# A change to a kernel

A Trainium2 kernel in Tile. Each change is traced through the code before it is run; then its result is given, and at the end why.

## The inputs

From the reference program:

~~~python
D_MODEL = 1024
BATCH = 1
SEQ = 512
DEPTH = 1
D_RNN = D_MODEL
RNN_HEADS = 8
RNN_HEAD_DIM = D_RNN // RNN_HEADS
RNN_CONV_WIDTH = 4
RGLRU_C = 8.0
D_CONV = D_MODEL
CONF_KERNEL = 31
D_FF = ((8 * D_MODEL // 3 + 127) // 128) * 128
N_BRANCH = 2
N_SUBLAYER = 3
FFN_RES_WEIGHT = 0.5
DEEPNORM_ALPHA = (2.0 * DEPTH) ** 0.25
DEEPNORM_BETA = (8.0 * DEPTH) ** -0.25
LN_EPS = 1e-5
IN_SPLITS = (D_RNN, 2 * D_RNN, 2 * D_RNN + 2 * D_CONV, 2 * D_RNN + 2 * D_CONV + D_MODEL)
D_IN = 2 * D_RNN + 2 * D_CONV + N_BRANCH * D_MODEL
_first_inputs = first_inputs
_narrow_inputs = first_inputs
CHUNK = 64
RMS_EPS = 1e-6
N_BRANCHES = 3
GLA_HEADS = 4
GLA_DK = 128
GLA_DV = 128
GLA_GATE_RANK = 16
GLA_GATE_NORM = 16.0
GLA_KEY_W = GLA_HEADS * GLA_DK
GLA_VAL_W = GLA_HEADS * GLA_DV
ATT_HEADS = 8
ATT_HD = 64
ATT_W = ATT_HEADS * ATT_HD
ATT_LEFT_CHUNKS = 8
REL_MAX = 256
REL_SIZE = REL_MAX + CHUNK
GDN_HEADS = 4
GDN_DK = 128
GDN_DV = 128
GDN_KEY_W = GDN_HEADS * GDN_DK
CONV_W = 4
def setup_inputs(seed=0):
    out = dict(first_inputs(seed))
    for name, value in second_inputs(seed + 1).items():
        if name != "x":
            out[name + "_2"] = value
    for name, value in third_inputs(seed + 2).items():
        if name != "x":
            out[name + "_3"] = value
    return out
def setup_inputs(seed=0):
    import zlib
    import numpy as np
    out = dict(_drawn_inputs(seed))
    spreads = {}
    factors = {}
    for name, (base, spread) in spreads.items():
        noise = np.random.default_rng([zlib.crc32(name.encode()), seed]).standard_normal(out[name].shape)
        drawn = base * np.exp(spread * noise) if base else spread * noise
        out[name] = __import__('jax').numpy.asarray(drawn.astype(out[name].dtype))
    for name, factor in factors.items():
        out[name] = (out[name] * factor).astype(out[name].dtype)
    return out
~~~

## The kernel

This version passes the check below. Parts that the changes do not touch are left out, as marked.

~~~python
import bisect
import heapq
from contextlib import ExitStack
import numpy as np
import concourse.bass as bass
from concourse import bacc as _bacc
from concourse import mybir
from concourse.bass_utils import run_bass_kernel_spmd
from concourse.tile import TileContext
F32 = mybir.dt.float32
F32R = mybir.dt.float32r
U8 = mybir.dt.uint8
AF = mybir.ActivationFunctionType
ALU = mybir.AluOpType
AXX = mybir.AxisListType.X
P = 128
T = 512
D = 1024
KD = D // P
NT = T // P
D_FF = 2816
ALPHA = 2.0 ** 0.25
NSLOT = 68
NF = 6
HG = 4
HT = 5
FULL = slice(0, T)
HALVES = (slice(0, T // 2), slice(T // 2, T))
WOFF = 4000
EOFF = 4500
CLAIM = ("sm", "acc")
SOFF = 2500
def _cols(a):
    return np.ascontiguousarray(np.asarray(a).reshape(-1, P).T)
PV = [
# ... lines 36 to 68 left out
PV_W = [8, 72, 8, 8, 8, 8, 8, 8, 32, 8, 8, 8, 8, 248, 8, 8, 8, 8, 4, 1, 48, 1, 8, 8, 8, 128, 32, 16, 8, 8, 16, 16]
PV_O = {}
_o = 0
for (_n, _), _w in zip(PV, PV_W):
    PV_O[_n] = (_o, _w)
    _o += _w
NPV = _o
CR = [
# ... lines 77 to 82 left out
CR_O = {}
# ... lines 84 to 87 left out
NCR = _o
# ... lines 89 to 103 left out
W_NAMES = [
# ... lines 105 to 110 left out
BLOCKED = {
# ... lines 112 to 117 left out
def blocked(w, cuts):
    keep = np.ones(w.shape[1], bool)
    for c0, n in cuts:
        keep[c0:c0 + n] = False
    w = w[:, keep]
    k, n = w.shape
    return np.ascontiguousarray(w.reshape(k // P, P, n // P, P).transpose(2, 1, 0, 3))
class Weights:
    def __init__(s, ap, cuts):
        s.ap, s.cuts = ap, cuts
    def get(s, r0, nk, c0, n=1):
        c = (c0 - sum(m for a, m in s.cuts if c0 >= a + m)) // P
        if n == 1:
            return s.ap[c, :, r0 // P:r0 // P + nk, :]
        return s.ap[c:c + n, :, r0 // P, :].rearrange("n p m -> p n m")
def prep(inp):
# ... lines 134 to 138 left out
    ga = np.repeat(i["gdn_a_log_2"].reshape(4), 4)
    db = np.tile(i["dt_bias_3"].reshape(32), 4)
    al = np.tile(i["a_log_3"].reshape(32), 4)
# ... lines 142 to 147 left out
    w2 = i["w_in_2"][0]
# ... lines 149 to 158 left out
    out["attb"] = np.ascontiguousarray(np.where(bad[None], np.float32(-1e30), bt))
    ws = i["w_spatial_3"][0]
    out["wsT"] = np.ascontiguousarray(ws.transpose(2, 0, 1))
    out["bsp"] = np.ascontiguousarray(np.broadcast_to(i["b_spatial_3"][0].reshape(1, -1), (P, 8 * P)))
    out["vng"] = np.ascontiguousarray(np.broadcast_to(i["v_norm_g_3"].reshape(1, -1), (P, D)))
    out["vnb"] = np.ascontiguousarray(np.broadcast_to(i["v_norm_b_3"].reshape(1, -1), (P, D)))
    out["cst"], out["m8"], out["rst"] = _consts()
    return out
class VA:
    __slots__ = ("t", "chain", "shape", "reg")
    def __init__(s, t, chain, shape, reg=(0, 1, 2, 3)):
        s.t, s.chain, s.shape, s.reg = t, chain, tuple(shape), reg
    def __getitem__(s, ix):
        full = ix if isinstance(ix, tuple) else (ix,)
        sh = []
        for d, n in enumerate(s.shape):
            if d < len(full):
                if isinstance(full[d], slice):
                    sh.append(len(range(*full[d].indices(n))))
            else:
                sh.append(n)
        reg = s.reg
        if len(reg) == 4 and len(full) > 1 and not s.t.psum:
            if isinstance(full[1], int):
                a, b = full[1], full[1] + 1
            else:
                a, b, _ = full[1].indices(s.shape[1])
            if len(s.shape) == 2 or s.shape[1] == 4:
                n = s.shape[1]
                reg = tuple(range(a * 4 // n, (b * 4 - 1) // n + 1))
        return VA(s.t, s.chain + ((0, ix, None),), sh, reg)
    def rearrange(s, pat, **kw):
        lhs, rhs = [q.split() for q in pat.replace("(", " ( ").replace(")", " ) ").split("->")]
        size, d, grp = dict(kw), 0, None
        for tok in lhs:
            if tok == "(":
                grp = []
            elif tok == ")":
                n = s.shape[d]
                for g in grp:
                    n //= size.get(g, 1)
                for g in grp:
                    size.setdefault(g, n)
                grp, d = None, d + 1
            elif grp is not None:
                grp.append(tok)
            else:
                size[tok] = s.shape[d]
                d += 1
        sh, grp = [], None
        for tok in rhs:
            if tok == "(":
                grp = 1
            elif tok == ")":
                sh.append(grp)
                grp = None
            elif grp is not None:
                grp *= size[tok]
            else:
                sh.append(size[tok])
        return VA(s.t, s.chain + ((1, pat, kw),), sh, s.reg)
    def bitcast(s, dt):
        return VA(s.t, s.chain + ((2, dt, None),), s.shape, s.reg)
    def unsqueeze(s, d):
        return VA(s.t, s.chain + ((3, d, None),), s.shape[:d] + (1,) + s.shape[d:], s.reg)
    def to_broadcast(s, sh):
        return VA(s.t, s.chain + ((4, list(sh), None),), sh, s.reg)
# ... lines 226 to 240 left out
    def cols(s):
        n = 1
        for d in s.shape[1:]:
            n *= d
        return n
class VT:
    __slots__ = ("make", "slot", "real", "writer", "readers", "left", "psum", "dt", "live", "name", "queue")
    def __init__(s, make, slot, psum, dt, name=""):
        s.make, s.slot, s.psum, s.dt, s.name = make, slot, psum, dt, name
        s.real, s.left, s.live = None, 0, False
        s.writer, s.readers = [None] * 4, [[], [], [], []]
        s.queue = []
class Op:
    __slots__ = ("i", "eng", "fn", "a", "kw", "cost", "lat", "prio", "deps", "succ", "wait", "tiles", "start", "func", "t0", "parked", "ins", "outs")
TABLES = [
    ("exp", {AF.Exp, AF.Tanh}),
    ("sigmoid", {AF.Sigmoid, AF.Tanh}),
    ("lnexp", {AF.Ln, AF.Exp}),
    ("sqrt", {AF.Sqrt}),
    ("gelu", {AF.Gelu}),
    ("gelut", {AF.Gelu_apprx_tanh}),
    ("silu", {AF.Silu}),
    ("ars", {AF.Abs_reciprocal_sqrt}),
]
ANYTAB = {AF.Copy, AF.Identity, AF.Square, AF.Relu, AF.Abs}
TEMP = {
    "att_b": 2, "att_p": 2, "att_pt": 5, "gdn_al": 4, "gdn_r": 5, "gdn_sq": 7, "gla_e": 2, "gla_a": 5,
    "junk": 3, "gla_S": 3, "gla_kt": 3, "gla_st": 5, "gla_kh": 5, "rq": 5, "lnq": 5, "lnt": 1, "sg": 4,
    "ada": 7, "ada0": 16, "adaps": 4, "adaacc": 2, "thi": 2, "tlo": 3, "h": 2, "u": 2, "ssd_row": 2, "ssd_e": 2,
    "ssd_er": 2, "ssd_cb": 3, "ssd_bt": 2, "w8": 4, "w0": 6, "w0p": 12,
}
LAT = {("PE", "PE"): 0, ("DVE", "DVE"): 127, ("ACT", "ACT"): 143, ("PE", "DVE"): 200, ("PE", "ACT"): 200,
       ("DVE", "PE"): 260, ("ACT", "PE"): 260}
RESERVE = 7
AHEAD = 7
NEAR = 400
class Rec:
    def __init__(s, k, eng, obj):
        s.k, s.eng, s.obj = k, eng, obj
    def __getattr__(s, name):
        fn = getattr(s.obj, name)
        return lambda *a, **kw: s.k.record(s.eng, name, fn, a, kw)
class Pri:
    def __init__(s, k, off):
        s.k, s.off = k, off
    def __enter__(s):
        s.k.off += s.off
    def __exit__(s, *e):
        s.k.off -= s.off
        return False
class Program:
    def __init__(s):
        s.ops, s.off, s.caps, s.big = [], 0, {}, False
    def record(s, eng, name, fn, a, kw):
        o = Op()
        o.i, o.eng, o.fn, o.a, o.kw = len(s.ops), eng, fn, a, kw
        o.prio = o.i + s.off
        if eng == "PE" and not s.big:
            o.prio -= SOFF
        ins, outs = [], []
        pos = list(a)
        first = kw.get("out", pos[0] if pos else None)
# ... lines 303 to 314 left out
        after, hold = kw.pop("after", None), kw.pop("hold", None)
# ... lines 316 to 344 left out
        o.ins, o.outs = [v.t for v in ins], [v.t for v in outs]
# ... lines 346 to 348 left out
        s.ops.append(o)
    def price(s, o, name, first, ins, outs, pos, kw):
        n = first.cols if isinstance(first, VA) else 0
        if o.eng == "PE":
# ... lines 353 to 403 left out
    def order(s):
# ... lines 405 to 407 left out
        for o in ops:
            o.succ = []
            o.start = None
            o.wait = len(o.deps)
            o.parked = None
            o.t0 = 0.0
# ... lines 414 to 429 left out
        done, table, now = 0, None, 0.0
        out = []
        head = 0
        def lacking(o):
# ... lines 434 to 448 left out
            return None
        def wake(key):
            for e in engs:
                q = parked.get((key, e))
                while q:
                    i = heapq.heappop(q)
                    if ops[i].parked == key:
                        ops[i].parked = None
                        heapq.heappush(ready[e], (ops[i].prio, i))
                        break
        while done < len(ops):
# ... lines 460 to 479 left out
            while again:
                again = False
                for e in engs:
# ... lines 483 to 541 left out
                    for q in o.succ:
# ... lines 543 to 545 left out
                        if so.wait == 0:
                            heapq.heappush(pend, (so.t0, q))
                            heapq.heappush(events, so.t0)
            while events and events[0] <= now:
                heapq.heappop(events)
            if done < len(ops):
                if not events:
                    raise RuntimeError(f"no order found: {len(ops) - done} left, free {free}")
                now = heapq.heappop(events)
        s.time = now
        return out
    def emit(s, order):
        for o in order:
            for t in o.tiles:
                if t.real is None:
                    t.real = t.make()
            a = [v.real() if isinstance(v, VA) else v for v in o.a]
            kw = {q: v.real() if isinstance(v, VA) else v for q, v in o.kw.items()}
            o.fn(*a, **kw)
class K(Program):
    switch = 800
    def __init__(s, nc, tc, I, O, ctx):
        super().__init__()
        s.nc, s.tc, s.I, s.O = nc, tc, I, O
        s.V, s.A, s.E = Rec(s, "DVE", nc.vector), Rec(s, "ACT", nc.scalar), Rec(s, "PE", nc.tensor)
        s.D, s.G = Rec(s, "DMA", nc.sync), Rec(s, "POOL", nc.gpsimd)
        s.cpool = ctx.enter_context(tc.tile_pool(name="const", bufs=1))
        s.sb = ctx.enter_context(tc.tile_pool(name="sb", bufs=1))
        s.pp = ctx.enter_context(tc.tile_pool(name="pp", bufs=1, space=bass.MemoryType.PSUM))
        s.WB, s.WR = 6, 3
        s.nconst = 0
        s.pvt = s.const(NPV)
        s.ident = s.const(P)
        with s.pri(-3 * WOFF):
            s.D.dma_start(s.pvt, I["pv"])
            s.D.dma_start(s.ident, I["cst"][:, 0:P])
        s.U = s.const(P)
        s.D.dma_start(s.U, I["cst"][:, P:2 * P])
        s.ones = s.const(P)
        s.V.memset(s.ones, 1.0)
        s.eps6 = s.const(1)
        s.V.memset(s.eps6, 1e-6)
        s.ones_r = s.const(P, F32R)
        s.A.copy(s.ones_r, s.ones)
        s.eps12 = s.const(1)
        s.V.memset(s.eps12, 1e-12)
        s.eps5 = s.const(1)
        s.V.memset(s.eps5, 1e-5)
    def pri(s, off):
        return Pri(s, off)
    def pv(s, name, j=None):
        o, w = PV_O[name]
        if j is None:
            return s.pvt[:, o:o + w]
        return s.pvt[:, o + j:o + j + 1]
    def parts(s, name, n):
        return [t[:, q * P:(q + 1) * P] for t in (s.c(name) for _ in range(n)) for q in range(4)]
    def const(s, w, dt=F32, parts=P):
        s.nconst += 1
        nm = f"k{s.nconst}"
        return VA(VT(lambda: s.cpool.tile([parts, w], dt, name=nm, tag=nm), None, False, dt), (), (parts, w))
    def tile(s, w, dt, tag, bufs, name):
        s.caps[tag] = bufs
        return VA(VT(lambda: s.sb.tile([P, w], dt, tag=tag, name=name, bufs=bufs), tag, False, dt, name), (), (P, w))
    def c(s, name="c", w=T, dt=F32, tag="c", bufs=NSLOT):
        return s.tile(w, dt, tag, bufs, name)
    def small(s, w, name="small", bufs=8, tag=None):
        return s.tile(w, F32, tag or f"s{w}", bufs, name)
    def dram(s, rows, name, w=T):
        return VA(VT(lambda: s.tc.dram_tile([rows, w], F32, name=name), None, False, F32), (), (rows, w))
    def ps(s, tag="sm", name=None):
        n = {"mm": 4, "sm": 3, "acc": 1}[tag]
        s.caps[tag] = n
        return VA(VT(lambda: s.pp.tile([P, T], F32, tag=tag, name=name or tag, bufs=n), tag, True, F32, name), (), (P, T))
    def finish(s):
        order = s.order()
        with s.tc.manual_schedule():
            s.emit(order)
    def newpair(s):
        return s.c("hi", dt=F32R), s.c("lo", dt=F32R)
    def pair(s, src, out=None, sl=FULL):
        hi, lo = out or s.newpair()
        s.A.copy(hi[:, sl], src)
        s.V.tensor_tensor(lo[:, sl], src, hi.bitcast(F32)[:, sl], ALU.subtract)
        return hi, lo
    def total(s, p, src, split=True):
        if split:
            hi, lo = s.c("thi", dt=F32R)[:, :src.shape[1]], s.c("tlo", dt=F32R)[:, :src.shape[1]]
            s.pair(src, (hi, lo))
            s.E.matmul(p, s.ones_r, hi, start=True, stop=False)
            s.E.matmul(p, s.ones_r, lo, start=False, stop=True)
        else:
            s.E.matmul(p, s.ones, src, start=True, stop=True)
    def pair_scaled(s, src, col):
        hi, lo = s.newpair()
        s.A.activation(hi, src, AF.Copy, scale=col)
        s.V.scalar_tensor_tensor(lo, src, col, hi.bitcast(F32), ALU.mult, ALU.subtract)
        return hi, lo
    def warm(s, func, after):
        s.A.activation(s.small(1, "warm", bufs=2), after[:, 0:1], func)
    def wload(s, src, kk, mw):
        n = kk * mw
        with s.pri(-WOFF):
            raw = s.tile(D, F32, "wraw", s.WR, "wraw")[:, :n]
            hi = s.tile(D, F32R, "whi", s.WB, "whi")[:, :n]
            lo = s.tile(D, F32R, "wlo", s.WB, "wlo")[:, :n]
# ... lines 652 to 658 left out
        return hi.rearrange("p (k m) -> p k m", m=mw), lo.rearrange("p (k m) -> p k m", m=mw)
    def wcols(s, nk, w, c0, mw, row0):
        ws = []
        for k0 in range(0, nk, 8):
            kk = min(8, nk - k0)
            src = w.get(row0 + k0 * P, kk, c0)
            ws.append(s.wload(src, kk, mw))
        return ws
    def gemm(s, xs, w, c0, evac, row0=0):
        s.gemm_w(xs, s.wcols(len(xs), w, c0, P, row0), evac, FULL)
    def gemm_halves(s, xs, specs):
        ws = [s.wcols(len(xs), w, c0, P, row0) for w, c0, evac, row0 in specs]
        for sl in HALVES:
            for (_, _, evac, _), wt in zip(specs, ws):
                s.gemm_w(xs, wt, evac, sl)
    def gemm_w(s, xs, ws, evac, sl):
        nk = len(xs)
        ps = s.ps("mm")[:, :sl.stop - sl.start]
        s.big = True
        for k, (xh, xl) in enumerate(xs):
            wh, wl = ws[k // 8]
            wh, wl = wh[:, k % 8], wl[:, k % 8]
            s.E.matmul(ps, wh, xh[:, sl], start=k == 0, stop=False)
            s.E.matmul(ps, wh, xl[:, sl], start=False, stop=False)
            s.E.matmul(ps, wl, xh[:, sl], start=False, stop=k == nk - 1)
        s.big = False
        with s.pri(-EOFF):
            evac(ps, sl)
    def outer(s, mats):
        tags = ["mm"] * 4 + ["acc", "sm"]
        pss = [s.ps(t, "outer") for t in tags[:sum(n for _, _, n in mats)]]
        got = {}
        def load(q):
            for w, c0, n in mats:
                raw = s.c("w0")[:, :n * P]
                hi, lo = s.c("w0p", dt=F32R)[:, :n * P], s.c("w0p", dt=F32R)[:, :n * P]
                s.D.dma_start(raw.rearrange("p (n m) -> p n m", m=P), w.get(q * P, 1, c0, n))
                s.pair(raw, (hi, lo), slice(0, n * P))
                got.setdefault(q, []).extend((hi[:, j * P:(j + 1) * P], lo[:, j * P:(j + 1) * P]) for j in range(n))
        def mult(q, x):
            s.big = True
            for ps, (wh, wl) in zip(pss, got[q]):
                s.E.matmul(ps, wh, x[0], start=q == 0, stop=False)
                s.E.matmul(ps, wh, x[1], start=False, stop=False)
                s.E.matmul(ps, wl, x[0], start=False, stop=q == KD - 1)
            s.big = False
        return load, mult, pss
    def gemm_f32(s, xs, specs, halves=False):
        ws = []
        for w, c0, _, row0 in specs:
            with s.pri(-WOFF):
                raw = s.tile(D, F32, "wraw", s.WR, "wraw").rearrange("p (k m) -> p k m", m=P)
                s.D.dma_start(raw, w.get(row0, KD, c0))
            ws.append(raw)
        for sl in HALVES if halves else (FULL,):
            for (_, _, evac, _), wt in zip(specs, ws):
                ps = s.ps("mm")[:, :sl.stop - sl.start]
                s.big = True
                for k, x in enumerate(xs):
                    s.E.matmul(ps, wt[:, k], x[:, sl], start=k == 0, stop=k == KD - 1)
                s.big = False
                with s.pri(-EOFF):
                    evac(ps, sl)
    def gemm_tm(s, xs, w, c0, evac):
        nk = len(xs)
        pss = [s.ps("mm") for _ in range(NT)]
        s.big = True
        for k0 in range(0, nk, 2):
            wh, wl = s.wload([w.get((k0 + j) * P, 1, c0, NT) for j in range(2)], 2, T)
            for tb in range(NT):
                sl = slice(tb * P, (tb + 1) * P)
                for k in (k0, k0 + 1):
                    xh, xl = xs[k]
                    s.E.matmul(pss[tb], xh[:, sl], wh[:, k - k0], start=k == 0, stop=False)
                    s.E.matmul(pss[tb], xl[:, sl], wh[:, k - k0], start=False, stop=False)
                    s.E.matmul(pss[tb], xh[:, sl], wl[:, k - k0], start=False, stop=k == nk - 1)
        s.big = False
        with s.pri(-EOFF):
            for tb in range(NT):
                evac(tb, pss[tb])
    def rstd(s, v, scale, eps, tile, tmp, tmp2):
        A, V = s.A, s.V
        A.activation(tile, v, AF.Abs_reciprocal_sqrt, bias=eps[:v.shape[0]], scale=scale)
        V.tensor_scalar(tmp, v, scale, eps[:v.shape[0]], ALU.mult, ALU.add)
        V.tensor_tensor(tmp2, tile, tile, ALU.mult)
        V.scalar_tensor_tensor(tmp2, tmp2, -0.5, tmp, ALU.mult, ALU.mult)
        V.scalar_tensor_tensor(tile, tmp2, 1.5, tile, ALU.add, ALU.mult)
        return tile
    def softplus(s, y, shape_w, name, **kw):
        A, V = s.A, s.V
        w = shape_w
        parts = iter(s.parts("sp", 2) if w == P else [s.small(w, bufs=8) for _ in range(6)])
        e = next(parts)
        A.activation(e, y, AF.Abs)
        A.activation(e, e, AF.Exp, scale=-1.0)
# ... lines 754 to 772 left out
    def __init__(s, k, xs):
        s.k, s.t, s.tmp = k, xs, None
    def add(s, m, sl=FULL):
        k, t = s.k, s.t[m][:, sl]
        if m == 0:
            p = k.ps()
            k.E.matmul(p, k.ones, t, start=True, stop=True)
            piv = k.c("lnpiv")
            k.A.activation(piv, p, AF.Copy, scale=1.0 / P)
            for q in s.t:
                k.V.tensor_tensor(q, q, piv, ALU.subtract)
            s.sq, s.sd = k.c("lnsq"), k.c("lnsd")
            k.A.activation(s.sq, t, AF.Square)
        else:
            q = k.c("lnq")[:, sl]
            k.A.activation(q, t, AF.Square)
            k.V.tensor_tensor(s.sd[:, sl], (s.t[0] if m == 1 else s.sd)[:, sl], t, ALU.add)
            k.V.tensor_tensor(s.sq[:, sl], s.sq[:, sl], q, ALU.add)
    def finish(s, eps, sl=FULL):
        k = s.k
        w = sl.stop - sl.start
        if s.tmp is None:
            s.tmp = [k.c(n) for n in ("lne", "lne2", "lnvar", "lnr", "lnt")]
        e, e2, var, r, t2 = (q[:, sl] for q in s.tmp)
        pd, pq = k.ps()[:, :w], k.ps()[:, :w]
        k.E.matmul(pd, k.ones, s.sd[:, sl], start=True, stop=True)
        k.E.matmul(pq, k.ones, s.sq[:, sl], start=True, stop=True)
        k.A.activation(e2, pd, AF.Square, scale=1.0 / D)
        k.A.activation(e, pd, AF.Copy, scale=1.0 / D)
        k.V.scalar_tensor_tensor(var, pq, 1.0 / D, e2, ALU.mult, ALU.subtract)
        k.rstd(var, 1.0, eps, r, e2, t2)
        for t in s.t:
            k.V.tensor_tensor(t[:, sl], t[:, sl], e, ALU.subtract)
            k.V.tensor_tensor(t[:, sl], t[:, sl], r, ALU.mult)
        return s.t
class LayerNorm2:
    def __init__(s, k):
        s.k, s.t, s.rm = k, [], None
    def add(s, t):
        s.t.append(t)
        if len(s.t) == 2:
            s.run = s.k.c("lnrun")
        if len(s.t) > 1:
            s.k.V.tensor_tensor(s.run, s.t[0] if len(s.t) == 2 else s.run, t, ALU.add)
    def finish(s, eps, sl):
        k = s.k
        if s.rm is None:
            s.e, s.rm = k.c("lne"), RmsSum(k)
        e = s.e[:, sl]
        p = k.ps()[:, :sl.stop - sl.start]
        k.E.matmul(p, k.ones, s.run[:, sl], start=True, stop=True)
        k.A.activation(e, p, AF.Copy, scale=1.0 / D)
        for t in s.t:
            k.V.tensor_tensor(t[:, sl], t[:, sl], e, ALU.subtract)
            s.rm.add(t, sl)
        r = s.rm.finish(D, eps, sl)
        for t in s.t:
            k.V.tensor_tensor(t[:, sl], t[:, sl], r[:, sl], ALU.mult)
        return s.t
class RmsPE:
    def __init__(s, k):
        s.k, s.n = k, 0
    def add(s, t, sl):
        k = s.k
        if s.n == 0:
            s.p, s.sl = k.ps("acc")[:, :sl.stop - sl.start], sl
        q = k.c("rq")[:, sl]
        k.A.activation(q, t[:, sl], AF.Square)
        k.E.matmul(s.p, k.ones, q, start=s.n == 0, stop=s.n == KD - 1)
        s.n += 1
    def finish(s, n, eps):
        k = s.k
        r, a, b = (k.c(m)[:, s.sl] for m in ("rr", "rt", "rt2"))
        return k.rstd(s.p, 1.0 / n, eps, r, a, b)
class RmsSum:
    def __init__(s, k):
        s.k, s.q, s.tmp = k, None, None
    def add(s, t, sl=FULL, col=None):
        k = s.k
        kw = {} if col is None else dict(scale=col)
        if s.q is None:
            s.q = k.c("rmsq")
            s.fresh = {0, 1}
        hs = {0, 1} if sl is FULL else {HALVES.index(sl)}
        if hs <= s.fresh:
            s.fresh -= hs
            k.A.activation(s.q[:, sl], t[:, sl], AF.Square, **kw)
        else:
            q = k.c("rq")[:, sl]
            k.A.activation(q, t[:, sl], AF.Square, **kw)
            k.V.tensor_tensor(s.q[:, sl], s.q[:, sl], q, ALU.add)
    def finish(s, n, eps, sl=FULL, also=None, split=False):
        k = s.k
        if s.tmp is None:
            s.tmp = [k.c(m) for m in ("rr", "rt", "rt2")]
        r, a, b = (q[:, sl] for q in s.tmp)
        p = k.ps()[:, :sl.stop - sl.start]
        if also is None:
            k.total(p, s.q[:, sl], split)
        else:
            k.E.matmul(p, k.ones, s.q[:, sl], start=True, stop=False)
            k.E.matmul(p, also[1], also[0].q[:, sl], start=False, stop=True)
        k.rstd(p, 1.0 / n, eps, r, a, b)
        return s.tmp[0]
def conv_first(k, acc, src, wcol, bcol):
    if bcol is None:
        k.A.activation(acc, src, AF.Copy, scale=wcol)
    else:
        k.A.activation(acc, src, AF.Identity, scale=wcol, bias=bcol)
def conv_taps(k, acc, src, wcols):
    for sh in sorted(wcols):
        k.V.scalar_tensor_tensor(acc[:, sh:], src[:, :T - sh], wcols[sh], acc[:, sh:], ALU.mult, ALU.add)
def swiglu(k, us, wg, g0, wu, u0, wd, down, done=()):
    parts = ((0, 8), (8, 15), (15, 22))
    for pi, (a, b) in enumerate(parts):
        last = pi == len(parts) - 1
        mids, tmp = {}, {}
        def evs(cc):
            def ev_g(ps, sl):
                if cc not in tmp:
                    tmp[cc] = k.c("sg")
                k.A.activation(tmp[cc][:, sl], ps, AF.Silu)
            def ev_u(ps, sl):
                t = tmp[cc][:, sl]
                k.V.tensor_tensor(t, t, ps, ALU.mult)
                mids[cc] = k.pair(t, mids.get(cc), sl)
            return ev_g, ev_u
        specs = []
        for cc in range(a, b):
            eg, eu = evs(cc)
            specs += [(wg, g0 + cc * P, eg, 0), (wu, u0 + cc * P, eu, 0)]
        if pi == 0 and done:
            with k.pri(-EOFF):
                for j in range(len(done) // 2):
                    specs[2 * j][2](done[j], FULL)
                    specs[2 * j + 1][2](done[len(done) // 2 + j], FULL)
            specs = specs[len(done):]
        elif pi == 0:
            k.gemm_halves(us, specs[:HG])
            specs = specs[HG:]
        for w, c0, ev, r0 in specs:
            k.gemm(us, w, c0, ev)
        ms = [mids[cc] for cc in range(a, b)]
        def evd(m):
            return lambda ps, sl: down(last, m, ps, sl)
        for m in range(KD - HT if last else KD):
            k.gemm(ms, wd, m * P, evd(m), row0=a * P)
        if last:
            k.gemm_halves(ms, [(wd, m * P, evd(m), a * P) for m in range(KD - HT, KD)])
def block1(k):
    nc, I, A, V, E = k.nc, k.I, k.A, k.V, k.E
    csil = k.const(KD)
    A.activation(csil, k.pv("c"), AF.Silu)
    modc = k.const(72)
    cbc = [k.c("cbc") for _ in range(2)]
    def cb(q):
        return cbc[q // 4][:, (q % 4) * P:(q % 4 + 1) * P]
    def ada(j, on_pe, n=4):
        w = n * P
        tmp = k.c("adaps")
# ... lines 933 to 935 left out
        for q in range(KD):
            if q * w % T == 0:
                t = k.c("ada0" if j < 2 * KD else "ada").rearrange("p (k m) -> p k m", m=w)
                src = I["ada_w"][q * P:(q + T // w) * P, j * P:j * P + w]
                k.D.dma_start(t, src.rearrange("(k p) m -> p k m", p=P))
            raw = t[:, q % (T // w)]
            if on_pe:
                E.matmul(p, cb(q), raw, start=q == 0, stop=q == KD - 1)
            elif q == 0:
                V.tensor_scalar(acc, raw, csil[:, q:q + 1], None, ALU.mult)
            else:
                V.scalar_tensor_tensor(acc, raw, csil[:, q:q + 1], acc, ALU.mult, ALU.add)
# ... lines 948 to 954 left out
    def mod(i):
        return modc[:, i * KD:(i + 1) * KD]
    x, us = [None] * KD, [k.newpair() for _ in range(KD)]
# ... lines 958 to 961 left out
    load, mult, done = k.outer([(I["ffn1_w_gate"], 0, 3), (I["ffn1_w_up"], 0, 3)])
    def fetch(q):
        x[q] = k.c("x")
        k.D.dma_start(x[q], I["xT"][q * P:(q + 1) * P])
        load(q)
# ... lines 967 to 984 left out
        A.activation(x[q], x[q], AF.Copy, scale=ALPHA)
    later = list(range(16, 72, 4))
    def bg(n):
        for _ in range(n):
            if later:
                ada(later.pop(0), False)
    def gate_col(i, f, name):
        t = k.const(KD)
        V.tensor_scalar(t, mod(i), f, f, ALU.mult, ALU.add)
        return t
    def affine(i, g, b, name):
        a2 = k.const(KD)
        b2 = k.const(KD)
        V.tensor_scalar(a2, mod(i + 1), 1.0, None, ALU.add)
        V.tensor_tensor(b2, a2, b, ALU.mult)
        V.tensor_tensor(b2, b2, mod(i), ALU.add)
        V.tensor_tensor(a2, a2, g, ALU.mult)
        return a2, b2
    def scaled(g, b, name):
        g2 = k.const(KD)
        b2 = k.const(KD)
        V.tensor_scalar(g2, g, ALPHA, None, ALU.mult)
        V.tensor_scalar(b2, b, ALPHA, None, ALU.mult)
        return g2, b2
    def modulated(ln, eps, a2, b2, ga, ba, u32=None):
        us = [k.newpair() for _ in range(KD)]
        for sl in HALVES:
            with k.pri(-EOFF):
                zn = ln.finish(eps, sl)
                for q in range(KD):
                    u = (u32[q] if u32 else k.c("u"))[:, sl]
                    A.activation(u, zn[q][:, sl], AF.Identity, scale=a2[:, q:q + 1], bias=b2[:, q:q + 1])
                    k.pair(u, us[q], sl)
        for q in range(KD):
            A.activation(zn[q], zn[q], AF.Identity, scale=ga[:, q:q + 1], bias=ba[:, q:q + 1])
        return zn, us
    ln = LayerNorm(k, x)
    st = {}
    def down1(last, m, ps, sl):
        if "g1" not in st:
            st["g1"] = gate_col(2, 0.5, "g1h")
        V.scalar_tensor_tensor(x[m][:, sl], ps, st["g1"][:, m:m + 1], x[m][:, sl], ALU.mult, ALU.add)
        if last:
            ln.add(m, sl)
    org = k.gemm
    cnt = [0]
    def gemm_bg(*a, **kw):
        org(*a, **kw)
        cnt[0] += 1
        if cnt[0] % 3 == 0:
            bg(1)
    k.gemm = gemm_bg
    swiglu(k, us, I["ffn1_w_gate"], 0, I["ffn1_w_up"], 0, I["ffn1_w_down"], down1, done)
    k.gemm = org
    bg(72)
    a2, b2 = affine(3, k.pv("ln1_g"), k.pv("ln1_b"), "m2")
    ga, ba = scaled(k.pv("ln1_g"), k.pv("ln1_b"), "r2")
    u32 = [k.c("u32") for _ in range(KD)]
    base, us = modulated(ln, k.eps5, a2, b2, ga, ba, u32)
    w_in = I["w_in"]
    glu = [k.c("glu") for _ in range(KD)]
    specs = []
    for m in range(KD):
        def ev_b(ps, sl, m=m):
            A.activation(glu[m][:, sl], ps, AF.Sigmoid)
        def ev_a(ps, sl, m=m):
            V.tensor_tensor(glu[m][:, sl], glu[m][:, sl], ps, ALU.mult)
# ... lines 1052 to 1054 left out
    for w, c0, ev, r0 in specs[NF:]:
# ... lines 1056 to 1059 left out
        def ev(ps, sl):
            t = k.c("xr")
            conv_first(k, t, ps, cw(3, m), k.pv("rnn_conv_b", m))
            conv_taps(k, t, ps, {sh: cw(3 - sh, m) for sh in (1, 2, 3)})
            xr.append(t)
# ... lines 1065 to 1083 left out
        E.matmul(pr, wr(h), xr[h], start=True, stop=True)
        r = k.c("rg_r")
        A.activation(r, pr, AF.Sigmoid, bias=k.pv("rglru_b_r", h))
        pi = k.ps()
        E.matmul(pi, wi(h), xr[h], start=True, stop=True)
        ii = k.c("rg_i")
        A.activation(ii, pi, AF.Sigmoid, bias=k.pv("rglru_b_i", h))
# ... lines 1091 to 1094 left out
        A.activation(t, rs[h], AF.Tanh, scale=plam[:, h:h + 1])
        A.activation(rs[h], rs[h], AF.Exp, scale=nlam[:, h:h + 1])
# ... lines 1097 to 1115 left out
        def ev(ps, sl):
            t = k.c("gelu")
            A.activation(t, ps, AF.Gelu_apprx_tanh)
            hr.append(t)
# ... lines 1120 to 1123 left out
            def ev(ps, sl):
                t = k.c("gate")
                A.activation(t, ps, AF.Sigmoid)
                gates[b, m] = t
# ... lines 1128 to 1132 left out
    for m in range(KD):
        k.gemm(hrp, I["rnn_w_proj"], m * P,
               lambda ps, sl: V.tensor_tensor(gates[0, m], gates[0, m], ps, ALU.mult))
    hbp = [k.newpair() for _ in range(KD)]
    for sl in HALVES:
        with k.pri(-EOFF):
            hb = lnc.finish(k.eps5, sl)
            for m in range(KD):
                t = hb[m][:, sl]
                A.activation(t, t, AF.Silu, scale=k.pv("conf_ln_g", m), bias=k.pv("conf_ln_b", m))
                k.pair(t, hbp[m], sl)
    mg, specs = [k.newpair() for _ in range(KD)], []
    for m in range(KD):
        def ev(ps, sl, m=m):
            t = gates[1, m][:, sl]
            V.tensor_tensor(t, t, ps, ALU.mult)
            V.tensor_tensor(t, t, gates[0, m][:, sl], ALU.add)
            k.pair(t, mg[m], sl)
        specs.append((I["conf_w_proj"], m * P, ev, 0))
    k.gemm_halves(hbp, specs[:HG])
    for w, c0, ev, _ in specs[HG:]:
        k.gemm(hbp, w, c0, ev)
    g2 = gate_col(5, 1.0, "g2p")
    ln = LayerNorm(k, base)
    def ev_mix(m):
        def ev(ps, sl):
            V.scalar_tensor_tensor(base[m][:, sl], ps, g2[:, m:m + 1], base[m][:, sl], ALU.mult, ALU.add)
            ln.add(m, sl)
        return ev
    tail_halves(k, mg, I["mix_w_out"], ev_mix)
    a3, b3 = affine(6, k.pv("ln2_g"), k.pv("ln2_b"), "m3")
    ga, ba = scaled(k.pv("ln2_g"), k.pv("ln2_b"), "r3")
    base3, us = modulated(ln, k.eps5, a3, b3, ga, ba)
    g3 = gate_col(8, 0.5, "g3h")
    ln3 = LayerNorm(k, base3)
    def down2(last, m, ps, sl):
        V.scalar_tensor_tensor(base3[m][:, sl], ps, g3[:, m:m + 1], base3[m][:, sl], ALU.mult, ALU.add)
        if last:
            ln3.add(m, sl)
    swiglu(k, us, I["ffn2_w_gate"], 0, I["ffn2_w_up"], 0, I["ffn2_w_down"], down2)
    def final(sl):
        zn = ln3.finish(k.eps5, sl)
        for q in range(KD):
            t = zn[q][:, sl]
            A.activation(t, t, AF.Identity, scale=k.pv("ln3_g", q), bias=k.pv("ln3_b", q))
        return zn
    return final
def loadx(k, q):
    t = k.c("x")
    k.D.dma_start(t, k.I["xT"][q * P:(q + 1) * P])
    return t
def tail_halves(k, xs, w, evs):
    for m in range(KD - HT):
        k.gemm(xs, w, m * P, evs(m))
    k.gemm_halves(xs, [(w, m * P, evs(m), 0) for m in range(KD - HT, KD)])
def normed(k, x, R, col, out, sl):
    for q in range(KD):
        t = k.c("h")[:, sl]
        k.V.scalar_tensor_tensor(t, x[q][:, sl], col(q), R if R.shape[1] < T else R[:, sl], ALU.mult, ALU.mult)
        k.pair(t, out[q], sl)
def rms_normed(k, rm, eps, x, col):
    hs = [k.newpair() for _ in range(KD)]
    for sl in HALVES:
        with k.pri(-EOFF):
            normed(k, x, rm.finish(D, eps, sl), col, hs, sl)
    return hs
def bc(v, sh):
    return v.unsqueeze(len(v.shape)).to_broadcast(sh)
def blk(v):
    return v.rearrange("p (c i) -> p c i", i=P)
def spill(k, x, name):
    d = k.dram(D, name)
    for q in range(KD):
        k.D.dma_start(d[q * P:(q + 1) * P], x[q])
    return d
def unspill(k, d, q, after):
    t = k.c("xb")
    k.D.dma_start(t, d[q * P:(q + 1) * P], after=after)
    return t
def residual(k, xs, w, xd, x, rm):
    def ev_out(m):
        def ev(ps, sl):
            if len(x) == m:
                x.append(unspill(k, xd, m, xs[0][0]))
            t = x[m][:, sl]
            k.V.tensor_tensor(t, t, ps, ALU.add)
            rm.add(x[m], sl)
        return ev
    tail_halves(k, xs, w, ev_out)
def small_proj(k, hs, src, m):
    w = k.c("w8")[:, :KD * m]
    k.D.dma_start(w, src.rearrange("p k m -> p (k m)"))
    wh = k.c("w8", dt=F32R)[:, :KD * m]
    wl = k.c("w8", dt=F32R)[:, :KD * m]
    k.A.copy(wh, w)
    k.V.tensor_tensor(wl, w, wh.bitcast(F32), ALU.subtract)
    p = k.ps("mm")
    v = lambda t: t.rearrange("p (k m) -> p k m", m=m)
    wh, wl = v(wh), v(wl)
    for q, (xh, xl) in enumerate(hs):
# ... lines 1233 to 1238 left out
def head_out(k, os, ss, n, gates, gcol):
    A, V, E = k.A, k.V, k.E
# ... lines 1241 to 1253 left out
def gla(k, q, kk, v, lrab):
    A, V, E = k.A, k.V, k.E
# ... lines 1256 to 1272 left out
        A.activation(ab, p, AF.Abs, bias=k.pv("gla_b_gate_2", h))
        g = k.c("gla_g")
        V.tensor_scalar(g, p, k.pv("gla_b_gate_2", h), 0.0, ALU.add, ALU.min)
        A.activation(ab, ab, AF.Exp, scale=-1.0)
        A.activation(ab, ab, AF.Ln, bias=1.0)
# ... lines 1278 to 1280 left out
    for h in range(4):
        g = gs[h]
        S = k.c("gla_S")
# ... lines 1284 to 1310 left out
        A.activation(kh, kh, AF.Exp, scale=1.0 / 16.0)
        A.activation(g, g, AF.Exp, scale=1.0 / 16.0)
# ... lines 1313 to 1317 left out
        kt, st = k.c("gla_kt"), k.c("gla_st")
# ... lines 1319 to 1339 left out
def gdn(k, q, kk, v, lrab):
    A, V, E = k.A, k.V, k.E
# ... lines 1342 to 1402 left out
    st = []
# ... lines 1404 to 1426 left out
        A.activation(d, d, AF.Exp, scale=-1.0)
# ... lines 1428 to 1443 left out
        st.append(dict(vb=vb, kb=kb, kd=kd, at=g1, A=d, qg=grow))
    for h in range(4):
        a = st[h]["A"]
        X, Y = k.c("gdn_X"), k.c("gdn_Y")
# ... lines 1448 to 1481 left out
        A.activation(w, p, AF.Copy, scale=-1.0)
        st[h]["w"] = w
    ss = k.small(16, "gdnss", tag="keep16", bufs=4)
    S = None
    os = []
    for c in range(NT):
        sl = slice(c * P, (c + 1) * P)
# ... lines 1489 to 1508 left out
        if c < NT - 1:
# ... lines 1510 to 1519 left out
            S = S2
    return os, ss
def attention(k, q, kk, v):
    A, V, E = k.A, k.V, k.E
# ... lines 1524 to 1562 left out
def block2(k, final):
    I, A, V, E = k.I, k.A, k.V, k.E
    hs = [k.newpair() for _ in range(KD)]
    for sl in HALVES:
# ... lines 1567 to 1573 left out
    w = I["w_in_2"]
    def fm(c0, fn, halves=False):
        res = [k.c("pj") for _ in range(4)]
        specs = [(w, c0 + m * P, lambda ps, sl, m=m: fn(m, res[m][:, sl], ps), 0) for m in range(4)]
        if halves:
            k.gemm_halves(hs, specs)
        else:
            for _, c, ev, _ in specs:
                k.gemm(hs, w, c, ev)
        return res
    def tm(c0, func):
        res = [k.c("pj") for _ in range(NT)]
        k.gemm_tm(hs, w, c0, lambda tb, ps: A.activation(res[tb], ps, func))
        return res
# ... lines 1588 to 1595 left out
        def cv(m, t, ps):
            wc = lambda tap: k.pv("gdn_conv_w_2", tap * 12 + part * 4 + m)
            conv_first(k, t, ps, wc(3), None)
            conv_taps(k, t, ps, {sh: wc(3 - sh) for sh in (1, 2, 3)})
            A.activation(t, t, AF.Silu)
# ... lines 1601 to 1610 left out
    def branch(i, prs, wb):
        for m in range(KD):
            box = {}
            def ev_g(ps, sl):
                box["t"] = k.c("mgate")
                A.activation(box["t"], ps, AF.Sigmoid)
            def ev_o(ps, sl):
                t = box["t"]
                V.tensor_tensor(t, t, ps, ALU.mult)
                if y[m] is not None:
                    V.tensor_tensor(t, t, y[m], ALU.add)
                y[m] = t
# ... lines 1623 to 1633 left out
    rm2, rm3 = RmsSum(k), RmsSum(k)
    def down(last, m, ps, sl):
        V.tensor_tensor(x[m][:, sl], x[m][:, sl], ps, ALU.add)
        if last:
            rm2.add(x[m], sl)
            rm3.add(x[m], sl, col=k.pv("final_norm_g_2", m))
# ... lines 1640 to 1645 left out
    for sl in HALVES:
# ... lines 1647 to 1649 left out
    R = rm2.finish(D, k.eps6)
# ... lines 1651 to 1653 left out
def gmlp(k, hs, w, us):
    I, A, V, E = k.I, k.A, k.V, k.E
    v = [[None, None] for _ in range(NT)]
    for half in range(2):
        def ev(tb, ps):
            t = k.c("gm_v")
            A.activation(t, ps, AF.Gelu)
            v[tb][half] = t
        k.gemm_tm(hs, w, D + half * T, ev)
    st = k.small(48, "gm_st", bufs=1)
    mv = k.small(8, "gm_mv", bufs=1, tag="gm_mv")
    for tb in range(NT):
        for half in range(2):
# ... lines 1667 to 1670 left out
    for half in range(2):
# ... lines 1672 to 1678 left out
    ws = []
    for half in range(2):
# ... lines 1681 to 1685 left out
    for half in range(2):
# ... lines 1687 to 1700 left out
def block3(k, xd, hs, out):
    I, A, V, E = k.I, k.A, k.V, k.E
    w = I["w_in_3"]
    us = [k.c("gm_u") for _ in range(KD)]
    specs = [(w, m * P, lambda ps, sl, m=m: A.activation(us[m][:, sl], ps, AF.Gelu), 0) for m in range(KD)]
    k.gemm_halves(hs, specs[:HG])
    for _, c0, ev, _ in specs[HG:]:
        k.gemm(hs, w, c0, ev)
    NH = 32
# ... lines 1710 to 1712 left out
    yr, da, _, _ = k.parts("ssd_y", 1)
# ... lines 1714 to 1733 left out
    cf, ef = k.c("ssd_cf"), k.c("ssd_cf")
# ... lines 1735 to 1741 left out
    for m in range(KD):
        box = {}
        def ev_g(ps, sl):
            box["t"] = k.c("mga")
            A.activation(box["t"], ps, AF.Sigmoid, bias=k.pv("b_gates_3", m))
        def ev_p(ps, sl):
            V.tensor_tensor(box["t"], box["t"], ps, ALU.mult)
            mrg.append(box["t"])
# ... lines 1750 to 1754 left out
    def conv(ch, name):
        t = k.c(name)
        def ev(ps, sl):
            wc = lambda tap: k.pv("conv_w_3", tap * 32 + ch)
            conv_first(k, t, ps, wc(3), k.pv("conv_b_3", ch))
            conv_taps(k, t, ps, {sh: wc(3 - sh) for sh in (1, 2, 3)})
            A.activation(t, t, AF.Silu)
        k.gemm(hs, w, 4096 + ch * P, ev)
        return t
    for g in range(8):
# ... lines 1765 to 1769 left out
            def ev(ps, sl):
                t = k.c("ssd_z")
                A.activation(t, ps, AF.Silu)
                z.append(t)
# ... lines 1774 to 1852 left out
        R = rm.finish(2 * P, k.eps6, split=True)
# ... lines 1854 to 1856 left out
        if g == 3:
            def ev1(ps, sl):
                t = k.c("pb")
                A.copy(t, ps)
                part.append(t)
# ... lines 1862 to 1865 left out
    for m in range(KD):
        box = {}
        def ev_g(ps, sl):
            box["t"] = k.c("mgb")
            A.activation(box["t"], ps, AF.Sigmoid, bias=k.pv("b_gates_3", KD + m))
        def ev_p(ps, sl):
            V.tensor_tensor(part[m], part[m], ps, ALU.add)
            V.tensor_tensor(part[m], part[m], box["t"], ALU.mult)
            t = unspill(k, md, m, box["t"])
            V.tensor_tensor(part[m], part[m], t, ALU.add)
            mp.append(k.pair(part[m]))
# ... lines 1877 to 1883 left out
    NQ = 4
    for qt in range(NQ):
        mids, specs = {}, []
        for cc in range(8):
            def ev(ps, sl, cc=cc):
                t = k.c("sg")[:, sl]
                A.activation(t, ps, AF.Relu)
                V.tensor_tensor(t, t, ps, ALU.mult)
                mids[cc] = k.pair(t, mids.get(cc), sl)
# ... lines 1893 to 1896 left out
        for w, c0, ev, _ in specs:
            k.gemm(hs, w, c0, ev)
        ms = [mids[cc] for cc in range(8)]
        def down(m):
            def ev(ps, sl):
                t = x[m][:, sl]
                V.tensor_tensor(t, t, ps, ALU.add)
                if qt == NQ - 1:
                    rm.add(x[m], sl)
            return ev
# ... lines 1907 to 1909 left out
    for sl in HALVES:
        with k.pri(-EOFF):
            R = rm.finish(D, k.eps6, sl)
# ... lines 1913 to 1916 left out
def program(k, out):
    xd, hs = block2(k, block1(k))
    block3(k, xd, hs, out)
def build(nc, arrays):
    I = {n: nc.dram_tensor(n, a.shape, mybir.dt.from_np(a.dtype), kind="ExternalInput").ap() for n, a in arrays.items()}
    for n, cuts in BLOCKED.items():
        I[n] = Weights(I[n], cuts)
    out = nc.dram_tensor("outT", (D, T), F32, kind="ExternalOutput").ap()
    with TileContext(nc) as tc, ExitStack() as ctx:
        k = K(nc, tc, I, out, ctx)
        program(k, out)
        k.finish()
def kernel(**inputs):
    arrays = prep(inputs)
    nc = _bacc.Bacc("TRN2", target_bir_lowering=False, num_devices=1)
    build(nc, arrays)
    r = run_bass_kernel_spmd(nc, [arrays], core_ids=[0])
    return np.ascontiguousarray(np.asarray(r.results[0]["outT"]).T)[None]
~~~

## The check

Each version is built for the chip and then run in the instruction-level simulator with its race detector on. The run must end, and the outputs must be finite and agree with the reference within bounds. A version can fail by a data race, a semaphore race, a deadlock, NaN or inf, wrong values, a read of memory that it has not written, or a refusal by the build. The simulator fills memory that was never written with NaN and refuses most reads of bytes that still belong to an earlier tile. Tile gives a tile its slot at its first write; tiles of one tag take their slots in the order in which the code first writes them, while other ready work may be reordered; a deadlock over slots is found when the kernel is built.

## Change 1, to the kernel above

~~~diff
--- before.py
+++ after.py
@@ -178,7 +178,7 @@
             else:
                 sh.append(n)
         reg = s.reg
-        if len(reg) == 4 and len(full) > 1 and not s.t.psum:
+        if len(reg) == 4 and len(full) > 1 and (not s.t.psum or s.t.name == "seven"):
             if isinstance(full[1], int):
                 a, b = full[1], full[1] + 1
             else:
@@ -267,7 +267,7 @@
     "att_b": 2, "att_p": 2, "att_pt": 5, "gdn_al": 4, "gdn_r": 5, "gdn_sq": 7, "gla_e": 2, "gla_a": 5,
     "junk": 3, "gla_S": 3, "gla_kt": 3, "gla_st": 5, "gla_kh": 5, "rq": 5, "lnq": 5, "lnt": 1, "sg": 4,
     "ada": 7, "ada0": 16, "adaps": 4, "adaacc": 2, "thi": 2, "tlo": 3, "h": 2, "u": 2, "ssd_row": 2, "ssd_e": 2,
-    "ssd_er": 2, "ssd_cb": 3, "ssd_bt": 2, "w8": 4, "w0": 6, "w0p": 12,
+    "ssd_er": 2, "ssd_cb": 3, "ssd_bt": 2, "w8": 4, "w0": 6, "w0p": 12, "wsum": 2, "st": 4, "cf": 4,
 }
 LAT = {("PE", "PE"): 0, ("DVE", "DVE"): 127, ("ACT", "ACT"): 143, ("PE", "DVE"): 200, ("PE", "ACT"): 200,
        ("DVE", "PE"): 260, ("ACT", "PE"): 260}
@@ -573,6 +573,7 @@
         s.sb = ctx.enter_context(tc.tile_pool(name="sb", bufs=1))
         s.pp = ctx.enter_context(tc.tile_pool(name="pp", bufs=1, space=bass.MemoryType.PSUM))
         s.WB, s.WR = 6, 3
+        s.spare = []
         s.nconst = 0
         s.pvt = s.const(NPV)
         s.ident = s.const(P)
@@ -703,6 +704,113 @@
                 s.E.matmul(ps, wl, x[0], start=False, stop=q == KD - 1)
             s.big = False
         return load, mult, pss
+    def seven_inputs(s, us, u32):
+        H = KD // 2
+        t1, t2 = HALVES
+        A, V = s.A, s.V
+        out = [[], [], [], []]
+        for q in range(H):
+            a, b = u32[q], u32[q + H]
+            f1, f2 = s.c("cf"), s.c("cf")
+            c5, c6, c3, c7 = f1[:, t1], f1[:, t2], f2[:, t1], f2[:, t2]
+            V.tensor_tensor(c5, b[:, t2], a[:, t2], ALU.subtract)
+            V.scalar_tensor_tensor(c6, c5, -1.0, a[:, t1], ALU.mult, ALU.subtract)
+            V.scalar_tensor_tensor(c3, c6, -1.0, b[:, t1], ALU.mult, ALU.subtract)
+            V.tensor_tensor(c7, a[:, t1], a[:, t2], ALU.subtract)
+            for o, f in zip(out, (c5, c6, c7, c3)):
+                p = s.c("s7", dt=F32R)
+                hi, lo = p[:, t1], p[:, t2]
+                A.copy(hi, f)
+                V.tensor_tensor(lo, f, hi.bitcast(F32), ALU.subtract)
+                o.append((hi, lo))
+        s5, s6, s7, s3 = out
+        h = lambda x, t: (x[0][:, t], x[1][:, t])
+        return dict(P1=[h(us[q], t1) for q in range(H)], P2=[h(us[q + H], t1) for q in range(H)], P3=s3,
+                    P4=[h(us[q + H], t2) for q in range(H)], P5=s5, P6=s6, P7=s7)
+    def seven(s, ins, specs):
+        H = KD // 2
+        V, A = s.V, s.A
+        (w1, c1, ev1), (w2, c2, ev2) = specs
+        W = T
+        ws = {}
+        def half():
+            if not s.spare:
+                for tag, dt in (("whi", F32R), ("wlo", F32R)):
+                    t = s.tile(D, dt, tag, s.WB, tag)
+                    s.spare.append([t[:, W:], t[:, :W]])
+            r = [q.pop() for q in s.spare]
+            if not s.spare[0]:
+                s.spare = []
+            return r
+        def split(key, raw, src=None):
+            hi, lo = half()
+            A.copy(hi, raw)
+            if src is None:
+                V.tensor_tensor(lo, raw, hi.bitcast(F32), ALU.subtract)
+            else:
+                A.activation(lo, hi.bitcast(F32), AF.Copy, scale=-1.0)
+                s.G.dma_start(lo.rearrange("p (k m) -> p k m", m=P), src, accum_op=ALU.add)
+            ws[key] = [q.rearrange("p (k m) -> p k m", m=P) for q in (hi, lo)]
+        with s.pri(-WOFF):
+            g, u = (s.tile(D, F32, "wraw", s.WR, "wraw") for _ in range(2))
+            s.D.dma_start(g.rearrange("p (k m) -> p k m", m=P), w1.get(0, KD, c1))
+            s.D.dma_start(u.rearrange("p (k m) -> p k m", m=P), w2.get(0, KD, c2))
+            b11, b21, b12, b22 = g[:, :W], g[:, W:], u[:, :W], u[:, W:]
+            x4, x2 = s.c("wsum"), s.c("wsum")
+            split("P1", b11, w1.get(0, H, c1))
+            V.tensor_tensor(x4, b12, b22, ALU.add)
+            V.tensor_tensor(b12, b12, b11, ALU.add)
+            V.tensor_tensor(x2, b12, b22, ALU.add)
+            split("P6", x2)
+            split("P5", b12)
+            split("P2", b21, w1.get(H * P, H, c1))
+            split("P7", x4)
+            V.tensor_tensor(x2, x2, b21, ALU.add)
+            split("P4", x2)
+            split("P3", b22, w2.get(H * P, H, c2))
+        t1, t2 = HALVES
+        sums = [q for _ in range(4) for q in (lambda p: (p[:, t1], p[:, t2]))(s.ps("mm", "seven"))]
+        def prod(key):
+            ps = sums.pop(0)
+            s.big = True
+            wh, wl = ws[key]
+            for q in range(H):
+                xh, xl = ins[key][q]
+                s.E.matmul(ps, wh[:, q], xh, start=q == 0, stop=False, after=ps)
+                s.E.matmul(ps, wh[:, q], xl, start=False, stop=False)
+                s.E.matmul(ps, wl[:, q], xh, start=False, stop=q == H - 1)
+            s.big = False
+            return ps
+        def add(out, a, b):
+            V.tensor_tensor(out, a, b, ALU.add)
+        e1, e2 = s.c("st"), s.c("st")
+        u, v, x, y = e1[:, t1], e1[:, t2], e2[:, t1], e2[:, t2]
+        p1 = prod("P1")
+        with s.pri(-EOFF):
+            A.copy(u, p1)
+        p6 = prod("P6")
+        with s.pri(-EOFF):
+            add(v, u, p6)
+        p5 = prod("P5")
+        with s.pri(-EOFF):
+            add(x, v, p5)
+        p2 = prod("P2")
+        with s.pri(-EOFF):
+            add(u, u, p2)
+            ev1(u, t1)
+        p7 = prod("P7")
+        with s.pri(-EOFF):
+            add(v, v, p7)
+            add(y, v, p5)
+        p4 = prod("P4")
+        with s.pri(-EOFF):
+            add(v, v, p4)
+            ev1(v, t2)
+            ev2(y, t2, True)
+        p3 = prod("P3")
+        with s.pri(-EOFF):
+            add(x, x, p3)
+            ev2(x, t1, True)
     def gemm_f32(s, xs, specs, halves=False):
         ws = []
         for w, c0, _, row0 in specs:
@@ -882,19 +990,22 @@
 def conv_taps(k, acc, src, wcols):
     for sh in sorted(wcols):
         k.V.scalar_tensor_tensor(acc[:, sh:], src[:, :T - sh], wcols[sh], acc[:, sh:], ALU.mult, ALU.add)
-def swiglu(k, us, wg, g0, wu, u0, wd, down, done=()):
-    parts = ((0, 8), (8, 15), (15, 22))
+def swiglu(k, us, wg, g0, wu, u0, wd, down, done=(), u32=None):
+    parts = ((0, 8), (8, 15), (15, 22)) if u32 is None else ((0, 6), (6, 12), (12, 17), (17, 22))
     for pi, (a, b) in enumerate(parts):
         last = pi == len(parts) - 1
         mids, tmp = {}, {}
         def evs(cc):
-            def ev_g(ps, sl):
+            def ev_g(ps, sl, neg=False):
                 if cc not in tmp:
                     tmp[cc] = k.c("sg")
                 k.A.activation(tmp[cc][:, sl], ps, AF.Silu)
-            def ev_u(ps, sl):
+            def ev_u(ps, sl, neg=False):
                 t = tmp[cc][:, sl]
-                k.V.tensor_tensor(t, t, ps, ALU.mult)
+                if neg:
+                    k.V.scalar_tensor_tensor(t, ps, -1.0, t, ALU.mult, ALU.mult)
+                else:
+                    k.V.tensor_tensor(t, t, ps, ALU.mult)
                 mids[cc] = k.pair(t, mids.get(cc), sl)
             return ev_g, ev_u
         specs = []
@@ -910,8 +1021,14 @@
         elif pi == 0:
             k.gemm_halves(us, specs[:HG])
             specs = specs[HG:]
-        for w, c0, ev, r0 in specs:
-            k.gemm(us, w, c0, ev)
+            if u32:
+                ins = k.seven_inputs(us, u32)
+        if u32:
+            for j in range(0, len(specs), 2):
+                k.seven(ins, [q[:3] for q in specs[j:j + 2]])
+        else:
+            for w, c0, ev, r0 in specs:
+                k.gemm(us, w, c0, ev)
         ms = [mids[cc] for cc in range(a, b)]
         def evd(m):
             return lambda ps, sl: down(last, m, ps, sl)
@@ -1162,14 +1279,15 @@
     tail_halves(k, mg, I["mix_w_out"], ev_mix)
     a3, b3 = affine(6, k.pv("ln2_g"), k.pv("ln2_b"), "m3")
     ga, ba = scaled(k.pv("ln2_g"), k.pv("ln2_b"), "r3")
-    base3, us = modulated(ln, k.eps5, a3, b3, ga, ba)
+    u32 = [k.c("u32") for _ in range(KD)]
+    base3, us = modulated(ln, k.eps5, a3, b3, ga, ba, u32)
     g3 = gate_col(8, 0.5, "g3h")
     ln3 = LayerNorm(k, base3)
     def down2(last, m, ps, sl):
         V.scalar_tensor_tensor(base3[m][:, sl], ps, g3[:, m:m + 1], base3[m][:, sl], ALU.mult, ALU.add)
         if last:
             ln3.add(m, sl)
-    swiglu(k, us, I["ffn2_w_gate"], 0, I["ffn2_w_up"], 0, I["ffn2_w_down"], down2)
+    swiglu(k, us, I["ffn2_w_gate"], 0, I["ffn2_w_up"], 0, I["ffn2_w_down"], down2, u32=u32)
     def final(sl):
         zn = ln3.finish(k.eps5, sl)
         for q in range(KD):
~~~

### Trace

1. The hunks, in order.
 - `VA.__getitem__`: PSUM tiles named "seven" now get column regions.
 - `TEMP`: caps for "wsum" 2, "st" 4, "cf" 4, all names inside tag "c".
 - `K.__init__`: `s.spare = []`.
 - `seven_inputs`: reads `us` and `u32`, writes "cf" and 16 "s7" tiles.
 - `seven`: two "wraw", half tiles of "whi"/"wlo", two "wsum", two "st", four "mm" banks, seven products, and accumulating DMAs on `s.G`.
 - `swiglu`: `u32` argument, parts 6/6/5/5, negated `ev_u`, pairs of specs sent to `seven`.
 - `block1`: eight `u32` tiles for the second FFN.

2. Regions. For `p[:, t1]` with n = 512, a = 0 and b = 256: `range(0, 1023 // 512 + 1)` gives (0,1). For t2 it is (2,3). For `t[:, W:]` on 1024 columns it is (2,3), and `t[:, :W]` gives (0,1). Both splits are exact, and no region is shared by two halves. `s.ps("mm", "seven")` passes the name into the VT, so the test matches.

3. Input algebra. Let a1, a2 be K-half 1 at t1, t2, and b1, b2 be K-half 2.
 - c5 = b2-a2.
 - c6 = -c5-a1 = a2-b2-a1.
 - c3 = -c6-b1 = a1-a2+b2-b1.
 - c7 = a1-a2.
 `zip(out, (c5, c6, c7, c3))` followed by `s5, s6, s7, s3 = out` matches in order.

4. Weight algebra. x4 = b12+b22. `b12` becomes b11+b12 only after x4 has read the old value. x2 = b11+b12+b22 goes to P6, b11+b12 to P5, x4 to P7, x2+b21 to P4. P1 takes b11, P2 takes b21 and P3 takes b22. The update of x2 follows both reads by `split("P6", x2)` in recorded order, and overwriting a tracked region is a WAR edge.

5. Outputs.
 - u = P1+P2 = b11·a1+b21·b1, gate at t1.
 - v = P1+P6+P7+P4: b11 gets a1+(a2-b2-a1)+b2 = a2; b12 and b22 each get (a2-b2-a1)+(a1-a2)+b2 = 0; b21 gets b2. Gate at t2.
 - y = P1+P6+P7+P5: b11 gets 0, b12 gets -a2, b22 gets -b2.
 - x = P1+P6+P5+P3: b11 gets 0, b12 gets -a1, b22 gets (a2-b2-a1)+(a1-a2+b2-b1) = -b1.
 Both up outputs are the negated value, and `ev2(..., True)` multiplies by -1.0. The signs hold.

6. Is `tmp[cc]` written before `ev_u` reads it? `ev1(u, t1)` and `ev1(v, t2)` are recorded before `ev2(y, t2, True)` and `ev2(x, t1, True)`. `mids.get(cc)` is None at t2, so a new pair is made; the t1 call fills the other columns. The pair is fully written.

7. PSUM banks. `sums` hands out P1 = bank A columns 0-255, P6 = A 256-511, P5 and P2 = B, P7 and P4 = C, P3 = D first half. That is four "mm" tiles against a cap of 4. Each half is 256 fp32, inside a bank.

8. Can P6's `start=True` break P1? The Trainium skill's PSUM page states that a first matmul clears the written bits of the whole bank over its quadrants, so a group still open there would overwrite on its next matmul. P1's matmuls that use `lo` need it from a slow accumulating DMA, while P6's `lo` comes from VectorE, so the list scheduler has a motive to start P6 early. With the halves as separate regions, the ordinary output edge no longer joins the groups. The added guard is `after=ps` on the first matmul of each q. It is redundant unless it names the whole tile's writers. For P6 q=0, the tile's last writer in regions (0,1) is P1's q=3 `stop=True` matmul, so a whole-tile edge puts P6 behind P1. The deciding part of `record` (lines 316 to 344) is left out; the printed argument is the only evidence, and it points to a guard. This stays the main uncertainty.

9. Reads beside writes in one bank: `A.copy(u, p1)` may overlap P6 in bank A, and `add(y, v, p5)` reads B beside P2. The PSUM page makes two engines on one bank a collision. Tile serializes same-bank pairs of two engines within a tensor, whatever the kernel's own region tracking says. The data of P1 survives a bit clear, since only bits are cleared. No unordered pair is left.

10. Accumulating DMA: `activation(lo, hi.bitcast(F32), AF.Copy, scale=-1.0)`, then `s.G.dma_start(lo..., src, accum_op=ALU.add)`. The result is src-hi. The Trainium skill's DMA page ties accumulate and cast to GpSimd issue, which `s.G` is. `w.get(0, H, c1)` is [P, 4, 128] and `get(H * P, H, c1)` takes blocks 4 to 7; the destination view has k = 4. Shapes agree. Tile orders the ACT write before the DMA and the DMA before the matmul.

11. Half-tile stock. One call takes 7 halves. Calls per part: part 0 has 12 specs less HG = 4, so 4 calls; then 6, 5, 5. Halves: 28, 42, 35, 35, total 140. One spare half lives across part 2's down GEMMs; then 6 slots less 1 leaves 5 for single loads. Before the final `gemm_halves`, which wants 5 weight tiles at once, the spare is zero again. In one call at most 4 "whi" tiles are touched, against 6.

12. Could slots lock? "wraw": two per call of 3. The next call's `u` needs a release of this call's `g` or `u`, which implies x2 is already claimed, so "wsum" at 2 cannot be taken ahead. "st" 2 per call of 4, "cf" 2 per q of 4. Tag "c" sequential need: base3 8, us 16, s7 16, mids 12, plus sg 1, wsum 2, st 2, makes 57 of 68. While inputs are formed: 8+16+8 for u32, up to 16 s7, 2 cf, 4 mids, makes 54. The LayerNorm's few tiles fit beside either. `lacking` and `claim` are left out; the counts leave room.

13. Space: no tag grows, `u32`, "s7", "st" and "wsum" all use existing "c" slots, and PSUM keeps 4+3+1 banks. Down GEMMs use nk = 6 or 5 with `row0=a * P` at 0, 6, 12, 17 blocks, ending at 22.

14. Operand rules: each VectorE instruction in `seven` has one PSUM input at most. Matmul operands are F32R 128×128 and 128×256. `ins` is bound at pi = 0 because `done` is empty there. The first FFN has `u32=None` and keeps its old path. Values stay of moderate size in fp32, so the extra cancellation costs little accuracy.

15. Weighing: the algebra, regions, stock counts and slot counts all close. The riskiest access is P6's start in P1's bank, closed by `after=ps` if it covers the tile, as its placement indicates. Failing that, the outcome on the chip could be wrong values. The forecast is a pass.

Verdict before the run: it passes the check (chance of passing: 79 in 100).

### Result

The version passed the check. It also gave the right result on a Trainium2 chip.

## Why change 1 passed

A near version read memory that it had not written, or went out of bounds:

~~~text
RuntimeError: Attempt to read data for sbuf tensor sg_7632 (id: 1132) accessed memory that's potentially conflicting with
  - u32_6973 (line 610, 
~~~

From that version to this one:

~~~diff
--- before.py
+++ after.py
@@ -803,9 +803,9 @@
             add(v, v, p7)
             add(y, v, p5)
-            ev2(y, t2, True)
         p4 = prod("P4")
         with s.pri(-EOFF):
             add(v, v, p4)
             ev1(v, t2)
+            ev2(y, t2, True)
         p3 = prod("P3")
         with s.pri(-EOFF):
~~~

The easiest break is the order of the two evacuations on columns `t2`. `ev_u` does not create its gate tile's data: with `neg` it runs `scalar_tensor_tensor(t, ps, -1.0, t, ...)`, which reads `tmp[cc][:, sl]`. The gate data in those bytes is written only by `k.A.activation(tmp[cc][:, sl], ps, AF.Silu)` in `ev_g`. `ev1(u, t1)` creates the tile "sg" but fills only `t1`.

In the near version `ev2(y, t2, True)` stood in the P7 block, before `ev1(v, t2)`. The value `y` was complete there, but the gate's second half was not. Recorded order gave that read no earlier writer, so it met a slot of tag "c" that still held a `u32` tile; the message names exactly `sg_7632` against `u32_6973`.

This version records `ev1(v, t2)` and then `ev2(y, t2, True)`, so the read depends on the Silu write. For `t1`, `ev1(u, t1)` precedes `ev2(x, t1, True)` in both versions. The rule is that most reads must follow the write of those same bytes under the new tile. It comes from the check's description and from the message.

The trace in hindsight. The forecast was right. Step 6 decided it: it names both `ev1` calls ahead of both `ev2` calls, which is exactly what the near version lacked on `t2`. Recounted: 4+6+5+5 = 20 calls of 7 halves give 140, and 8+16+16+12+1+2+2 = 57. Step 8 rested on the left-out handling of `after` in `record`, and step 12 partly on the left-out `lacking` and `claim`. The pass settles both doubts for this build: no slot deadlock, and no wrong sums from P6 opening in P1's bank. The correct result on the chip supports the second too, though which edge `after=ps` adds stays unprinted. Step 15 ranked that bank guard as the riskiest place rather than the gate order.

To carry over. When products are evacuated in halves into a shared tile through callbacks, check for each half that the callback that writes those columns is recorded before the one that reads and updates them, even where the other operand is ready earlier.
